# A change to a kernel

A Trainium2 kernel in raw Bass. Each change is traced through the code before it is run; then its result is given, and at the end why.

## The inputs

From the reference program:

~~~python
D_MODEL = 1024
BATCH = 1
SEQ = 1024
DEPTH = 1
HEAD_DIM = 64
SSM_WIDTH = 3 * D_MODEL // 8
FFT_WIDTH = D_MODEL // 4
ATT_WIDTH = D_MODEL - SSM_WIDTH - FFT_WIDTH
SSM_GROUP = 16
SSM_GROUPS = SSM_WIDTH // SSM_GROUP
SSM_STATE = 64
FFT_HEADS = FFT_WIDTH // HEAD_DIM
N_Q_HEADS = ATT_WIDTH // HEAD_DIM
N_KV_HEADS = 2
GQA_GROUP = N_Q_HEADS // N_KV_HEADS
KV_WIDTH = N_KV_HEADS * HEAD_DIM
IN_WIDTH = SSM_WIDTH + FFT_WIDTH + ATT_WIDTH + 2 * KV_WIDTH
WINDOW = 128
BLOCK = 128
KV_SPAN = 3 * BLOCK
D_FF = ((8 * D_MODEL // 3 + 255) // 256) * 256
DT_MIN = 1e-3
DT_MAX = 1e-1
RMS_EPS = 1e-6
NEG_INF = -1e30
PLE_DIM = 256
A_Q_HEADS = 8
A_KV_HEADS = 2
A_GROUP = A_Q_HEADS // A_KV_HEADS
A_WINDOW = 128
B_HEADS = 8
B_PATTERNS = ((128, 1), (512, 4), (2048, 16))
N_HEADS_TOTAL = A_Q_HEADS + B_HEADS
A_Q = A_Q_HEADS * HEAD_DIM
A_KV = A_KV_HEADS * HEAD_DIM
B_W = B_HEADS * HEAD_DIM
D_IN = A_Q + 2 * A_KV + 3 * B_W
D_MIX = A_Q + B_W
D_FF_2 = 2816
NUM_BUCKETS = 32
def setup_inputs(seed=0):
    out = dict(first_inputs(seed))
    for name, value in second_inputs(seed + 1).items():
        if name != "x":
            out[name + "_2"] = value
    return out
def setup_inputs(seed=0):
    import zlib
    import numpy as np
    out = dict(_drawn_inputs(seed))
    spreads = {}
    factors = {'b_ada': 2.981,
     'lam_re': 64.0,
     'log_dt': 24.352,
     'conv_b': 8.0,
     'ffn1_post_g_2': 3.534,
     'sinks_2': 8.0,
     'ffn2_pre_g_2': 3.091,
     'ffn2_post_g_2': 4.49,
     'ple_pre_g_2': 23.616,
     'lam_im': 8.0,
     'b_re': 8.0,
     'b_im': 8.0,
     'c_re': 8.0,
     'c_im': 8.0,
     'ple_post_g_2': 3.883}
    for name, (base, spread) in spreads.items():
        noise = np.random.default_rng([zlib.crc32(name.encode()), seed]).standard_normal(out[name].shape)
        drawn = base * np.exp(spread * noise) if base else spread * noise
        out[name] = __import__('jax').numpy.asarray(drawn.astype(out[name].dtype))
    for name, factor in factors.items():
        out[name] = (out[name] * factor).astype(out[name].dtype)
    return out
~~~

## The kernel

This version passes the check below. Parts that the changes do not touch are left out, as marked.

~~~python
import itertools
from contextlib import ExitStack
import concourse.bass as bass
from concourse import mybir
F32, F32R = mybir.dt.float32, mybir.dt.float32r
ACT, ALU, AX = mybir.ActivationFunctionType, mybir.AluOpType, mybir.AxisListType
P = 128
KB = 1024
SBUF0 = 16512
SEQ, D, HD = 1024, 1024, 64
KT = D // P
TT = SEQ // P
FF = 2816
FT = FF // P
CL = 2
SN = FT - CL
# ... lines 17 to 73 left out
def build(nc, t, out, last=6):
    ctx = ExitStack()
    with ctx:
# ... lines 77 to 79 left out
        def S(name):
            if name not in sems:
                sems[name] = ctx.enter_context(nc.semaphore(name))
            return sems[name]
# ... lines 84 to 130 left out
        cset = [at(f"cset{i}", [P, 2, 2, 512], F32, o * KB) for i, o in enumerate((80, 24))]
# ... lines 132 to 152 left out
        PS = ctx.enter_context(nc.psum_tensor("PS", [P, 8, 512], F32))
# ... lines 154 to 165 left out
        G_UP = [seg("up0", "pair", cols(t["w_up"]), CL)]
        G_DN = [[seg("dn0", "rows", rows(t["w_down"][0]), FT // 2) for _ in range(2)]]
        G_UP += [seg("up1", "pair", cols(t["ffn1_w_gu_2"]), CL)]
# ... lines 169 to 171 left out
        G_UP += [seg("up2", "pair", cols(t["ffn2_w_gu_2"]), CL)]
# ... lines 173 to 180 left out
        def w_view(b, kind, which):
            v = {"raw": w_raw, "hi": w_hi, "lo": w_lo}[which][b]
# ... lines 183 to 200 left out
        def stream_load(e, first, end):
            for _, kind, ap, n, g0 in segs:
                lo, hi = max(first, g0), min(end, g0 + n)
                if lo < hi:
                    repeat(e, hi - lo, NBUF, lambda i, j, turn: load_chunk(
# ... lines 206 to 292 left out
        def prep_act(e):
# ... lines 294 to 299 left out
            for a in range(2):
                for c in range(2):
                    for h in range(2):
                        r = slice(h * HD, (h + 1) * HD)
                        e.activation(bd[r, a, c, h * HD:(h + 1) * HD], PS[r, 0, (a * 2 + c) * HD:(a * 2 + c + 1) * HD],
                                     ACT.Copy, scale=1.0 / 256).then_inc(S("ff_bd"), 1)
# ... lines 306 to 374 left out
        def gates_act(e):
            e.wait_ge(S("ad_mm"), 32)
            e.activation(modr[:], PS[0:8, 0, :], ACT.Copy).then_inc(S("md2"), 1)
# ... lines 378 to 472 left out
        def chain_dve(e):
# ... lines 474 to 510 left out
            for w in (1, 2, 4):
                lo, hi = slice(1, w + 1), slice(w + 1, 2 * w + 1)
# ... lines 513 to 516 left out
                tt(pr[:, hi, :], u, v, ALU.subtract)
                tt(u, pr[:, lo, :], iw, ALU.mult)
                tt(v, pi[:, lo, :], rw, ALU.mult)
                tt(pi[:, hi, :], u, v, ALU.add)
# ... lines 521 to 654 left out
        def norm_scale_act(e, n, T):
            e.wait_ge(S("m_r"), n * 8 + T + 1)
            e.activation(xrow(n, T), norm_row(n, T), ACT.Copy, scale=stat[:, 5, T:T + 1]).then_inc(S("m_xn"), 1)
# ... lines 658 to 709 left out
        def norm_out_act(e, n, hf):
# ... lines 711 to 715 left out
            for q in range(hf * KT, hf * KT + KT):
# ... lines 717 to 719 left out
                if n > 1:
                    e.activation(HI(k, hf), src, ACT.Copy, scale=g[:, k:k + 1]).then_inc(S("ht_f"), 1)
# ... lines 722 to 743 left out
        def rows_chunk_pe(e, g, b, lhs, free, first, end, p):
            e.wait_ge(S("w_split"), g + 1)
            wh, wl = w_view(b, "rows", "hi"), w_view(b, "rows", "lo")
# ... lines 747 to 771 left out
        def down_pe(e, p):
            for grp in range(2):
# ... lines 774 to 780 left out
                evs = 6 * SN * (F_OF[p] + 1)
# ... lines 782 to 786 left out
        def split_a(e, p, grp, m, j0, act):
# ... lines 788 to 790 left out
            if act:
                g = NG_G[p][grp] + m
                wait_alone(e, S("w_used"), g - 2, S("idc"))
                e.activation(a_hi[b][:], src, ACT.Copy).then_inc(S("a_hi"), 1)
# ... lines 795 to 903 left out
        PLAIN = {1: (4, P), 2: (0, 0)}
        SUM_NO = {0: 1, 3: 2, 4: 3, 5: 4, 6: 5}
        BANK = (0, 1, 2, 3, 1, 4, 2)
        class Slots:
            def __init__(self, f):
                b = [(G_UP[f] + i) % NBUF * 16 for i in range(3)]
                at_ = [R2 + (b[p // 4] + p % 4 * 4) * KB for p in range(7)]
                self.lo = [at(f"sl{f}{p}", [P, 4, P], F32R, o) for p, o in enumerate(at_)]
                self.sum = [at(f"ss{f}{p}", [P, 4, P], F32, o) for p, o in enumerate(at_)]
                self.hi = [at(f"sh{f}{p}", [P, 4, P], F32R, o + 2 * KB) for p, o in enumerate(at_)]
                self.raw = [at(f"sr{f}{r}", [P, KT, 256], F32, R2 + (b[2] + r * 8) * KB) for r in range(2)]
            def part(self, c, k, n):
                return self.raw[c % 2][:, k:k + 4, n:n + P]
        slots = [Slots(f) for f in range(3)]
        h_part = lambda kh, hf: (hh[hf][:, 4 * kh:4 * kh + 4, :], hl1[kh][:] if hf else hl0[:, 4 * kh:4 * kh + 4, :])
        X_OF = [(x_hi[0][:], x_lo[0][:]), (x_hi[1][:], x_lo[1][:]), (x_hi[2][:], x_lo[2][:]), h_part(1, 1),
                h_part(1, 0), h_part(0, 0), h_part(0, 1)]
        def slot_free(e, f, c, p):
            if c == 0:
                e.wait_ge(S("w_used"), G_UP[f] + (1 if p < 4 else 2))
            else:
                e.wait_ge(S("s_pd"), 7 * (f * SN + c - 1) + p + 1)
        def raw_loaded(e, f, c):
            e.wait_ge(S(f"sr_ld{c % 2}"), 32 * ((f * SN + c) // 2 + 1))
        def quick_sp(e, f):
            w = (t["w_up"], t["ffn1_w_gu_2"], t["ffn2_w_gu_2"])[f]
            ap = cols(w)
            for c in range(SN):
                n = f * SN + c
                if c == 0:
                    e.wait_ge(S("w_used"), G_UP[f])
                if c > 1:
                    e.wait_ge(S("s_sum"), 5 * (n - 1))
                    e.wait_ge(S("s_op"), 7 * (n - 2) + 3)
                for h in range(2):
                    e.dma_start(slots[f].raw[c % 2][:, :, h * P:h * P + P], ap[:, :, (c + CL) * P + h * FF:(c + CL + 1) * P + h * FF])\
                     .then_inc(S(f"sr_ld{c % 2}"), 16)
            n = (f + 1) * SN
            g = G_UP[f] + CL
            e.wait_ge(S("s_sum"), 5 * n)
            e.wait_ge(S("s_op"), 7 * (n - 1) + 3)
            stream_load(e, g, g + 1)
            e.wait_ge(S("s_pd"), 7 * n - 3)
            stream_load(e, g + 1, g + 2)
            e.wait_ge(S("s_pd"), 7 * n)
        def turned_sums_pool(e, f):
            n, x0 = NORM_OF[f], XP * f
            e.wait_ge(S("ht_lo"), 16 * n + 8)
            e.wait_ge(S("ht_f"), 16 * n + 8)
            for kh in range(2):
                hi, lo = h_part(kh, 0)
                for k in range(4):
                    e.tensor_tensor(x_raw[kh][:, k, :], hi[:, k, :].bitcast(F32), lo[:, k, :].bitcast(F32), ALU.add).then_inc(S("x_p"), 1)
            for h in range(2):
                e.wait_ge(S(f"x_st{h}"), 64 * n)
            e.wait_ge(S("m_xn"), 4 * n + 4)
            e.wait_ge(S("m_xd"), 4 * n + 4)
            e.wait_ge(S("x_p"), x0 + 8)
            for k in range(4):
                e.tensor_tensor(x_sum[1][:, k, :], x_raw[1][:, k, :], x_raw[0][:, k, :], ALU.subtract).then_inc(S("x_p"), 1)
            e.wait_ge(S("x_p"), x0 + 12)
            e.tensor_copy(x_hi[1][:], x_sum[1][:]).then_inc(S("x_p"), 1)
            e.wait_ge(S("x_p"), x0 + 13)
            for k in range(4):
                e.tensor_tensor(x_lo[1][:, k, :], x_sum[1][:, k, :], x_hi[1][:, k, :].bitcast(F32), ALU.subtract).then_inc(S("x_p"), 1)
            hi, lo = h_part(0, 1)
            for k in range(4):
                e.wait_ge(S("ht_lo"), 16 * n + 9 + k)
                e.wait_ge(S("ht_f"), 16 * n + 9 + k)
                e.tensor_tensor(x_tmp[2][:, k, :], hi[:, k, :].bitcast(F32), lo[:, k, :].bitcast(F32), ALU.add).then_inc(S("x_p"), 1)
        def turned_sums_dve(e, f):
            n, c0, p0 = NORM_OF[f], 9 * f, XP * f
            for h in range(2):
                e.wait_ge(S(f"x_st{h}"), 64 * n)
            e.wait_ge(S("ht_lo"), 16 * n + 16)
            e.tensor_tensor(x_t22[:], *(v.bitcast(F32) for v in h_part(1, 1)), ALU.add).then_inc(S("x_sums"), 1)
            e.wait_ge(S("x_sums"), c0 + 1)
            e.wait_ge(S("x_p"), p0 + 4)
            e.tensor_tensor(x_sum[0][:], x_raw[0][:], x_t22[:], ALU.add).then_inc(S("x_sums"), 1)
            e.wait_ge(S("x_p"), p0 + 12)
# ... lines 984 to 995 stand in the diff
            if i > 1:
                e.wait_ge(S("w_used"), G_UP[f] + 2)
            src = x_sum[p] if i < 2 else x_raw[3 - i]
            e.activation(X_OF[p][0], src[:], ACT.Copy).then_inc(S("x_h"), 1)
        def turned_low_dve(e, f, i):
            p, _ = TURNED[i]
            e.wait_ge(S("x_h"), 4 * f + i + 1)
            src = x_sum[p] if i < 2 else x_raw[3 - i]
            e.tensor_tensor(X_OF[p][1], src[:], X_OF[p][0].bitcast(F32), ALU.subtract).then_inc(S("x_sums"), 1)
        def weight_sum_dve(e, f, c, p):
            k0, n0, k1, n1, op = SUMS[p]
            raw_loaded(e, f, c)
            slot_free(e, f, c, p)
            s = slots[f]
            e.tensor_tensor(s.sum[p][:], s.part(c, k0, n0), s.part(c, k1, n1), op).then_inc(S("s_sum"), 1)
        def weight_high(e, f, c, p):
            n, s = f * SN + c, slots[f]
            if p in SUMS:
                e.wait_ge(S("s_sum"), 5 * n + SUM_NO[p])
                src = s.sum[p][:]
            else:
# ... lines 1017 to 1035 stand in the diff
            g0, n = G_UP[f], NORM_OF[f]
            def part(u):
                b, m = (g0 + u // 2) % NBUF, u % 2
                wh, wl = w_view(b, "cols", "hi"), w_view(b, "cols", "lo")
                return lambda k: (wh[:, k, m * P:(m + 1) * P], wl[:, k, m * P:(m + 1) * P])
            first_pe(e, n, [(g0 + u // 2, part(u), "w_used" if u % 2 else None) for u in range(4)])
            s = slots[f]
            for c in range(SN):
                n = f * SN + c
                acs, evs = 4 * n, 6 * n
                for p in range(7):
                    e.wait_ge(S("s_op"), 7 * n + p + 1)
                    if c == 0:
                        if p == 0:
                            e.wait_ge(*((S("f_act"), 2 * FT + 1 + FT * (f - 1)) if f else (S("f_tap"), 2)))
                            e.wait_ge(S("x_sums"), 9 * f + 4)
                        elif p == 1:
# ... lines 1053 to 1059 stand in the diff
                            e.wait_ge(*((S("f_act"), 2 * FT + 2 + FT * (f - 1)) if f else (S("f_tap"), 6)))
                        elif p == 6:
                            e.wait_ge(S("x_sums"), 9 * f + 9)
                    elif p == 0:
                        e.wait_ge(S("s_ac"), acs - 2)
                    elif p in (1, 2, 3, 5):
                        e.wait_ge(S("s_ev"), evs - 6 + {1: 3, 2: 6, 3: 2, 5: 5}[p])
                    if p == 4:
                        e.wait_ge(S("s_ac"), acs + 3)
                    elif p == 6:
                        e.wait_ge(S("s_ac"), acs + 4)
                    xh, xl = X_OF[p]
                    for k in range(4):
                        mm = three(e, [PS[:, BANK[p], :]], (s.hi[p][:, k, :], s.lo[p][:, k, :]), [(xh[:, k, :], xl[:, k, :])],
                                   k == 0 and p not in (4, 6), k == 3, p in (1, 2, 4, 6))
                    mm.then_inc(S("s_pd"), 1)
        NORM_OF = [1, 2, 4]
        def a_store_act(e, f, i):
            e.wait_ge(S("f_out"), 3 + FT * f + i)
            e.dma_start(ad[:, :, i, :], cset[i % 2][:, 0]).then_inc(S(f"a_st{i % 2}"), 16)
        def a_back_act(e, f, piece):
            if piece == 0:
                for h in range(2):
                    e.wait_ge(S(f"a_st{h}"), 16 * (11 * f + 6))
                e.wait_ge(S("x_sums"), 9 * f + 9)
                e.dma_start(aT[:, 0, 0:12, :], ad[:, 0, 0:12, :]).then_inc(S("a_ld0"), 16)
                return
            if piece == 1:
                for h in range(2):
                    e.wait_ge(S(f"a_st{h}"), 16 * 11 * (f + 1))
                e.wait_ge(S("s_pd"), 7 * SN * (f + 1))
                e.dma_start(aT[:, 0, 12:FT, :], ad[:, 0, 12:FT, :]).then_inc(S("a_ld1"), 16)
            else:
                e.dma_start(aT[:, 1], ad[:, 1]).then_inc(S("a_ld1"), 16)
        one_of = lambda i, tap, c: vec[:, VC["conv_w"] + (2 * tap + c) * FT + i:VC["conv_w"] + (2 * tap + c) * FT + i + 1]
        bias_of = lambda i, c: vec[:, VC["conv_b"] + c * FT + i:VC["conv_b"] + c * FT + i + 1]
        def taps(f, i):
            return 4 * i
        def whole_act(e, f, i):
            o = 4 * i
            gate, val = PSr[:, o * 512:(o + 2) * 512], PSr[:, (o + 2) * 512:(o + 4) * 512]
            e.wait_ge(S("w_used"), G_UP[f] + i + 1)
            e.wait_ge(S("f_out"), i + 2 + FT * f)
            if f:
                e.activation(act1[:], gate, ACT.Silu).then_inc(S("f_act"), 1)
                return
            e.activation(act1[:], gate, ACT.Identity, scale=one_of(i, 1, 0), bias=bias_of(i, 0)).then_inc(S("f_act"), 1)
            e.activation(cset[i][:, 0].rearrange("p h n -> p (h n)"), val, ACT.Identity, scale=one_of(i, 1, 1), bias=bias_of(i, 1))\
             .then_inc(S("f_act"), 1)
        def whole_gelu_act(e, i):
            e.wait_ge(S("f_tap"), taps(0, i) + 2)
            e.activation(act1[:], act1[:], ACT.Gelu_apprx_tanh).then_inc(S("f_gelu"), 1)
        def conv_dve(e, dst, src, i, c, done):
            e.scalar_tensor_tensor(dst[:, 1:], src[:, 0:SEQ - 1], one_of(i, 0, c), dst[:, 1:], ALU.mult, ALU.add).then_inc(S("f_tap"), 1)
            e.wait_ge(S("f_tap"), done + 1)
            e.scalar_tensor_tensor(dst[:, 0:SEQ - 1], src[:, 1:], one_of(i, 2, c), dst[:, 0:SEQ - 1], ALU.mult, ALU.add)\
             .then_inc(S("f_tap"), 1)
        def whole_taps_dve(e, i, c):
            o = 4 * i + 2 * c
            e.wait_ge(S("f_act"), 2 * i + 1 + c)
            conv_dve(e, cset[i][:, 0].rearrange("p h n -> p (h n)") if c else act1, PSr[:, o * 512:(o + 2) * 512], i, c, taps(0, i) + 2 * c)
        def whole_out_dve(e, f, i):
            o = 4 * i + 2
            a = cset[i][:, 0].rearrange("p h n -> p (h n)")
            if f:
                e.wait_ge(S("f_act"), 2 * FT + 1 + FT * (f - 1) + i)
                e.tensor_tensor(a, act1[:], PSr[:, o * 512:(o + 2) * 512], ALU.mult).then_inc(S("f_out"), 1)
                return
# ... lines 1128 to 1147 stand in the diff
                bank = lambda b: PS[:, b, :]
# ... lines 1149 to 1169 stand in the diff
                    e.activation(gate, gate, ACT.Silu).then_inc(S("f_act"), 1)
                else:
                    e.wait_ge(S("f_out"), i + 2)
                    e.activation(act1[:], gate, ACT.Identity, scale=one_of(i, 1, 0), bias=bias_of(i, 0)).then_inc(S("f_act"), 1)
                    e.wait_ge(S("f_tap"), taps(f, i) + 2)
                    e.activation(act1[:], act1[:], ACT.Gelu_apprx_tanh).then_inc(S("f_gelu"), 1)
                ahead(4)
                ahead(5)
                if i == FT - 1:
                    e.wait_ge(S("a_ld0"), 16 * (f + 1))
                    e.wait_ge(S("s_pd"), 7 * n + 6)
                    split_a(e, P_OF[f], 0, 0, 0, True)
                if not f:
                    e.wait_ge(S("s_ev"), 6 * n + 6)
                    e.activation(gate, val, ACT.Identity, scale=one_of(i, 1, 1), bias=bias_of(i, 1)).then_inc(S("f_act"), 1)
                ahead(6)
            split_a(e, P_OF[f], 0, 1, 1, True)
            a_store_act(e, f, FT - 1)
            split_a(e, P_OF[f], 0, 2, 2, True)
        def up_dve(e, f):
            turned_sums_dve(e, f)
# ... lines 1191 to 1196 stand in the diff
                weight_sum_dve(e, f, 0, 5)
# ... lines 1198 to 1211 stand in the diff
                turned_low_dve(e, f, 3)
            for i in range(CL, FT):
                c = i - CL
                n = f * SN + c
                s = cset[i % 2]
                def evict(out, b, op):
                    e.tensor_tensor(out, out, PS[:, b, :], op).then_inc(S("s_ev"), 1)
                def ahead(p):
                    if c + 1 < SN:
                        weight_sum_dve(e, f, c + 1, p)
                gate, val = (s[:, j].rearrange("p h n -> p (h n)") for j in range(2))
                ahead(0)
                e.wait_ge(S("s_pd"), 7 * n + 4)
                e.wait_ge(S("s_ac"), 4 * n + 4)
                evict(s[:, 0, 1], 3, ALU.add)
                evict(s[:, 0, 0], 3, ALU.subtract)
                ahead(3)
                e.wait_ge(S("s_pd"), 7 * n + 5)
                e.wait_ge(S("s_ev"), 6 * n + 2)
                evict(s[:, 0, 0], 1, ALU.add)
                ahead(4)
                if not f:
                    e.wait_ge(S("f_act"), 2 * i + 1)
                    conv_dve(e, act1, gate, i, 0, taps(f, i))
                e.wait_ge(S("s_pd"), 7 * n + 6)
                evict(s[:, 1, 0], 4, ALU.add)
                evict(s[:, 1, 1], 4, ALU.subtract)
                ahead(5)
                if i == FT - 1:
                    split_a(e, P_OF[f], 0, 0, 0, False)
                e.wait_ge(S("s_pd"), 7 * n + 7)
                e.wait_ge(S("s_ev"), 6 * n + 5)
                evict(s[:, 1, 1], 2, ALU.add)
                ahead(6)
                if f:
                    e.wait_ge(S("f_act"), 2 * FT + 1 + FT * (f - 1) + i)
                    e.wait_ge(S("s_ev"), 6 * n + 6)
                    e.tensor_tensor(gate, gate, val, ALU.mult).then_inc(S("f_out"), 1)
                else:
                    e.wait_ge(S("f_act"), 2 * i + 2)
                    conv_dve(e, gate, val, i, 1, taps(f, i) + 2)
                    e.wait_ge(S("f_gelu"), i + 1)
                    e.wait_ge(S("f_tap"), taps(f, i) + 4)
                    e.tensor_tensor(gate, act1[:], gate, ALU.mult).then_inc(S("f_out"), 1)
            split_a(e, P_OF[f], 0, 1, 1, False)
        fT = at("fT", [P, 2, SEQ], F32, 52 * KB)
        zh = [at(f"zh{i}", [P, SEQ], F32R, i * 4 * KB) for i in range(2)]
        zl = [at(f"zl{i}", [P, SEQ], F32R, 8 * KB + i * 4 * KB) for i in range(2)]
        zv = at("zv", [P, SEQ], F32, 16 * KB)
        vbias = at("vbias", [P, 640], F32, 20 * KB)
        Z1 = [(0, "u", 0, P, 0, 0, 0), (0, "u", P, P, 0, 0, 1), (1, "u", 0, P, 0, 0, 2), (1, "f", P, P, 0, 0, 0),
              (2, "f", 0, P, 0, 0, 1), (2, "q", P, P, 0, 0, 0), (4, "p", 0, P, 0, 0, 0), (3, "q", 0, P, 0, 0, 1),
              (4, "p", 0, P, 0, 0, 1), (3, "q", P, P, 0, 0, 2), (4, "k", 0, P, 0, 0, 3), (4, "v", P, P, 0, 8, 0)]
        u_tr = at("u_tr", [P, 3, CH, NCH], F32, 16 * KB)
        Z2 = [(0, "q", 0, P, 0, 0, 0), (0, "q", P, P, 0, 0, 1), (1, "q", 0, P, 0, 0, 2), (1, "q", P, P, 0, 0, 3),
              (2, "k", 0, P, 0, 0, 4), (2, "v", P, P, 0, 8, 0)]
        Z2 += [(3 + r // 2, "q" if r < 4 else "k", r % 2 * P, P, 0, 0, 5 + r) for r in range(8)]
        Z2 += [(7 + c, "v", 0, 256, 4 * h, 4, P + 256 * c) for c in range(2) for h in range(2)]
        ZS = [(Z1, G_Z1), (Z2, G_Z2)]
        Z_TO_DRAM = [[w for w, s in enumerate(slots) if s[1] in "qkv"] for slots, _ in ZS]
        def z_slots(z):
            slots, _ = ZS[z]
            own = [[w for w, s in enumerate(slots_) if s[1] != "p"] for slots_, _ in ZS]
            last = lambda k, w: max(x for x in own[k] if ZS[k][0][x][0] == ZS[k][0][w][0]) == w
            inner = sum(not last(k, w) for k in range(z) for w in own[k])
            kept = sum(len(Z_TO_DRAM[k]) for k in range(z))
            for w, s in enumerate(slots):
                end = s[1] != "p" and last(z, w)
                yield w, s, end, inner, kept
                inner += s[1] != "p" and not end
                kept += s[1] in "qkv"
        def z_count(z, w, kinds):
            return sum(1 for k, s in enumerate(ZS[z][0]) if k < w and s[1] in kinds)
        def z_freed(e, z, w):
            kind = ZS[z][0][w][1]
            if kind in "uf":
                e.wait_ge(S("z_uf"), z_count(z, w + 1, "uf"))
            elif kind == "p":
                e.wait_ge(S("pw_ev"), z_count(z, w + 1, "p") + 1)
            elif z and kind == "v":
# ... lines 1292 to 1297 left out
        def z_pe(e, z):
            slots, g0 = ZS[z]
            n = 0 if z == 0 else 3
            def part(c, c0, width):
                b = (g0 + c) % NBUF
                wh, wl = w_view(b, "cols", "hi"), w_view(b, "cols", "lo")
# ... lines 1304 to 1306 left out
            for w, (c, kind, c0, width, t0, nt, to), end, _, _ in z_slots(z):
# ... lines 1308 to 1315 left out
                wh, wl = w_view(b, "cols", "hi"), w_view(b, "cols", "lo")
# ... lines 1317 to 1351 left out
        def z_act(e, z):
# ... lines 1353 to 1356 left out
            for w, (c, kind, c0, width, t0, nt, to), end, inner, q in z_slots(z):
# ... lines 1358 to 1365 left out
                if kind == "u":
                    e.activation(u_tr[:, to], src.rearrange("p (n t) -> p t n", t=CH), ACT.Copy).then_inc(S("z_uf"), 1)
                    e.wait_ge(S("z_uf"), to + 1)
                    e.dma_start(ud[to * P:(to + 1) * P], u_tr[:, to]).then_inc(S("u_st"), 16)
                elif kind == "f":
                    e.activation(fT[:, to, :], src, ACT.Copy).then_inc(S("z_uf"), 1)
# ... lines 1372 to 1378 left out
        def z_dve(e, z):
            if z:
                e.wait_ge(S("vr_ld"), 16 * N_VR + 32)
            for w, (c, kind, c0, width, t0, nt, to), end, inner, q in z_slots(z):
# ... lines 1383 to 1394 left out
                hi = zh[q % 2][:].bitcast(F32)
                if z and kind == "v":
# ... lines 1397 to 1402 left out
                    e.tensor_tensor(zl[q % 2][:], zv[:], hi, ALU.subtract).then_inc(S("z_lo"), 1)
                    continue
                e.wait_ge(S("z_hi"), q + 1)
                e.scalar_tensor_tensor(zl[q % 2][:], src, z_bias(z, kind, to), hi, ALU.add, ALU.subtract)\
# ... lines 1407 to 1432 left out
        def fft_pe(e):
# ... lines 1434 to 1454 left out
            for m in range(2):
# ... lines 1456 to 1458 left out
                wh, wl = w_view(b, "rows", "hi"), w_view(b, "rows", "lo")
                for kk in range(2):
                    T = 2 * m + kk
                    for c in (1, 0):
                        for a in range(2):
                            cs = slice(a * 256 + c * P, a * 256 + (c + 1) * P)
                            hi, lo = (v[:, T].rearrange("p a n -> p (a n)")[:, cs] for v in (fp_hi, fp_lo))
                            w = slice(c * 512, (c + 1) * 512)
                            mm = three(e, [PS[:, 2 * c + a, :]], (hi, lo), [(wh[:, kk, w], wl[:, kk, w])], T == 0, T == 3 and c == 1)
# ... lines 1468 to 1476 left out
        def fft_act(e):
            for T in range(5):
# ... lines 1479 to 1483 left out
                if T < 4:
                    e.activation(fp_hi[:, T, :, :].rearrange("p a n -> p (a n)"), PS[:, 4 + T, :], ACT.Copy).then_inc(S("ff_hi"), 1)
                else:
                    e.activation(row_hi[:], PS[0:1, 0, 0:2 * P], ACT.Copy).then_inc(S("ff_hi"), 1)
            e.wait_ge(S("ff_ld"), 80)
            e.activation(altc[:], altc_raw[:], ACT.Copy).then_inc(S("ff_hi"), 1)
            e.activation(altr[:], altr_raw[:], ACT.Copy).then_inc(S("ff_hi"), 1)
            e.wait_ge(S("ff_p"), 6)
            e.activation(yf[:, :, 512:513], PS[:, 4, 0:4].rearrange("p (a o) -> p a o", o=2)[:, :, 0:1], ACT.Copy).then_inc(S("ff_hi"), 1)
            e.wait_ge(S("ff_o"), 1)
            e.activation(os_[:], PS[:, 2:4, :], ACT.Copy).then_inc(S("ff_hi"), 1)
            for hf in range(2):
                e.wait_ge(S("ff_fold"), 3 + hf + 1)
                e.wait_ge(S("ff_hi"), 8)
                e.activation(hh[hf][:, 3:5, :], yf[:, :, hf * 512:hf * 512 + 512], ACT.Copy).then_inc(S("ff_hi"), 1)
# ... lines 1499 to 1545 left out
        def rotations_dve(e):
# ... lines 1547 to 1555 left out
            def times(t_, k, lo, n, hi):
                ta.settle()
                x, y = t_[:, :, :, hi:hi + n], turn_y[:, :, :, 0:n]
# ... lines 1559 to 1609 left out
        def g_scaled_act(e, i):
            for d in range(2):
                q = PRD + 1 if d == 0 else PR
                for g in range(GSUB):
                    r = d * G + i * GSUB + g
                    for k in range(CH):
                        op = e.activation(gs_[:, :, d, g, k * GC:(k + 1) * GC], bb[:, :, r, :], ACT.Copy, scale=stn[:, q + k, r:r + 1])
# ... lines 1617 to 1688 left out
        def gated_act(e, q):
            m, hf = q // 2, q % 2
            e.wait_ge(S("gl_y"), m + 1)
            e.activation(HI(m, hf), sig[:, m, hf * 512:hf * 512 + 512], ACT.Copy).then_inc(S("gl_h"), 1)
        def ssm_pe(e):
# ... lines 1694 to 1748 left out
            wh, wl = w_view(g % NBUF, "glu", "hi"), w_view(g % NBUF, "glu", "lo")
# ... lines 1750 to 1768 left out
        def ssm_act(e):
            def kernel_(i):
                e.wait_ge(S("ss_k"), i + 1)
                wait(e, S("kd"), 16 * i)
                e.activation(ksb[:, :, 0:240], PS[0:GC, 1:3, :].rearrange("p b (g n) -> p (b g) n", n=256)[:, :, 0:240],
                             ACT.Copy).then_inc(S("ss_kc"), 1)
            def states(i):
                for h in range(2):
                    e.wait_ge(S("ss_gp"), 2 * i + h + 1)
                    e.activation(gT[h][:].rearrange("p d g n -> p (d g n)"), PSr[:, (2 + h) * SEQ:(3 + h) * SEQ], ACT.Copy)\
# ... lines 1779 to 1794 left out
            for m, hf in YH_ORDER:
# ... lines 1796 to 1799 left out
                e.activation(half(HI(m, hf)), y_half(m, hf), ACT.Copy).then_inc(S("ss_yh"), 1)
# ... lines 1801 to 1903 left out
        def tab_act(e, q):
            k, c, c1 = PIECES[q]
            e.wait_ge(S("tb_mm"), q + 1)
            e.activation(tst[k][:, c:c1], PS[0:16, 2 + q % 2, 0:c1 - c], ACT.Copy, scale=8.0).then_inc(S("tb_ev"), 1)
# ... lines 1908 to 2062 left out
        def att_act(e, s, a):
            n, g_ = s.h0 * TT, s.h0 * 2
            def high(m):
# ... lines 2066 to 2069 left out
                for q, c0, c1 in chunks:
                    e.wait_ge(S("at_tr"), s.ch0 + q + 1)
                    e.activation(a.ph[m // 4 % 2][:, c0 - kb0:c1 - kb0, b % 4 * P:(b % 4 + 1) * P],
                                 PS[:, TURN_BANK[q % 3], 0:(c1 - c0) * P].rearrange("p (k n) -> p k n", n=P), ACT.Copy)\
                     .then_inc(S("at_hi"), 1)
            def y_part(g):
# ... lines 2076 to 2079 left out
                e.activation(a.t[g % 2][r], PS[o, 6, :], ACT.Copy).then_inc(S("at_yp"), 1)
            def y_high(g):
                d = s.units[4 * g][0]
                e.wait_ge(S("at_ad"), g_ + g + 1)
                e.activation(HI(d.slot, g % 2), a.t[g % 2][:], ACT.Copy).then_inc(S("at_yh"), 1)
# ... lines 2085 to 2189 left out
        def ple_turned_act(e):
            e.wait_ge(S("pl_t"), 1)
            e.activation(p_hi[:].rearrange("p k n -> p (k n)"), PSr[:, 2048:4096], ACT.Copy).then_inc(S("pl_hi"), 1)
# ... lines 2193 to 2196 left out
        def ple_pe(e):
# ... lines 2198 to 2200 left out
            def gate_tiles(m, tiles):
# ... lines 2202 to 2204 left out
                wh, wl = w_view(g % NBUF, "rows", "hi"), w_view(g % NBUF, "rows", "lo")
# ... lines 2206 to 2255 left out
        with nc.Block() as block:
            @block.sync
            def _(e):
# ... lines 2259 to 2265 left out
                stream_load(e, G_OUT1[0] + 2, G_UP[0] + CL)
                quick_sp(e, 0)
                stream_load(e, G_UP[0] + CL + 2, G_UP[1] + CL)
                quick_sp(e, 1)
                stream_load(e, G_UP[1] + CL + 2, G_Z2 + 9)
# ... lines 2271 to 2274 left out
                stream_load(e, G_OUT2[0] + 2, G_UP[2] + CL)
                quick_sp(e, 2)
                stream_load(e, G_UP[2] + CL + 2, G_DN[2][1] + NBUF)
# ... lines 2278 to 2282 left out
            def _(e):
# ... lines 2284 to 2287 left out
                stream_split(e, G_OUT1[0] + 2, G_UP[0] + CL)
                turned_sums_pool(e, 0)
                quick_pool(e, 0)
                stream_split(e, G_UP[0] + CL, G_UP[1] + CL)
                turned_sums_pool(e, 1)
                quick_pool(e, 1)
                stream_split(e, G_UP[1] + CL, G_OUT2[0] + 2)
                att_pool(e, att_ab, mem_ab)
                stream_split(e, G_OUT2[0] + 2, G_UP[2] + CL)
                turned_sums_pool(e, 2)
                quick_pool(e, 2)
                stream_split(e, G_UP[2] + CL, g_end)
# ... lines 2300 to 2410 left out
~~~

## The check

Each version is built for the chip and then run in the instruction-level simulator with its race detector on. The run must end, and the outputs must be finite and agree with the reference within bounds. A version can fail by a data race, a semaphore race, a deadlock, NaN or inf, wrong values, a read of memory that it has not written, or a refusal by the build. The simulator fills memory that was never written with NaN and refuses most reads of bytes that still belong to an earlier tile.

## Change 1, to the kernel above

~~~diff
--- before.py
+++ after.py
@@ -984,12 +984,15 @@
             e.tensor_tensor(x_raw[1][:], x_raw[1][:], x_t22[:], ALU.add).then_inc(S("x_sums"), 1)
             weight_sum_dve(e, f, 0, 0)
             turned_low_dve(e, f, 0)
+            if not f:
+                whole_taps_dve(e, 0, 0)
             e.wait_ge(S("x_p"), p0 + 21)
             e.tensor_tensor(x_sum[2][:], x_tmp[2][:], x_t22[:], ALU.subtract).then_inc(S("x_sums"), 1)
+            weight_sum_dve(e, f, 0, 3)
+        def turned_last_dve(e, f):
             e.tensor_tensor(x_raw[0][:], x_raw[0][:], x_tmp[2][:], ALU.add).then_inc(S("x_sums"), 1)
-            weight_sum_dve(e, f, 0, 3)
-        XP = 28
-        TURNED = ((0, 2), (2, 6), (4, 3), (6, 6))
+        XP = 21
+        TURNED = ((0, 2), (2, 5), (4, 3), (6, 7))
         def turned_high_act(e, f, i):
             p, need = TURNED[i]
             e.wait_ge(S("x_sums"), 9 * f + need)
@@ -1017,19 +1020,12 @@
                 raw_loaded(e, f, c)
                 slot_free(e, f, c, p)
                 src = s.part(c, *PLAIN[p])
-            if c == 0:
-                e.tensor_copy(s.hi[p][:], src).then_inc(S("x_p"), 1)
-            else:
-                e.activation(s.hi[p][:], src, ACT.Copy).then_inc(S("s_hi"), 1)
+            e.activation(s.hi[p][:], src, ACT.Copy).then_inc(S("s_hi"), 1)
         def quick_pool(e, f):
             s = slots[f]
             for c in range(SN):
                 for p in range(7):
-                    if c == 0:
-                        weight_high(e, f, c, p)
-                        e.wait_ge(S("x_p"), XP * f + 22 + p)
-                    else:
-                        e.wait_ge(S("s_hi"), 7 * (f * (SN - 1) + c - 1) + p + 1)
+                    e.wait_ge(S("s_hi"), 7 * (f * SN + c) + p + 1)
                     src = s.sum[p][:] if p in SUMS else s.part(c, *PLAIN[p])
                     e.tensor_tensor(s.lo[p][:], src, s.hi[p][:].bitcast(F32), ALU.subtract).then_inc(S("s_op"), 1)
         def up_pe(e, f):
@@ -1053,7 +1049,7 @@
                             e.wait_ge(S("x_p"), XP * f + 17)
                         elif p == 2:
                             e.wait_ge(*((S("f_out"), 3 + FT * f) if f else (S("f_tap"), 4)))
-                            e.wait_ge(S("x_sums"), 9 * f + 7)
+                            e.wait_ge(S("x_sums"), 9 * f + 6)
                         elif p == 4:
                             e.wait_ge(S("x_sums"), 9 * f + 8)
                         elif p == 5:
@@ -1128,20 +1124,39 @@
             e.wait_ge(S("f_gelu"), i + 1)
             e.wait_ge(S("f_tap"), taps(f, i) + 4)
             e.tensor_tensor(a, act1[:], a, ALU.mult).then_inc(S("f_out"), 1)
+        def copies_act(e, f, i):
+            n, s = f * SN + i - CL, cset[i % 2]
+            e.wait_ge(S(f"a_st{i % 2}"), 16 * (11 * f + i // 2))
+            e.wait_ge(S("s_pd"), 7 * n + 1)
+            e.activation(s[:, 0, 0], PS[:, 0, :], ACT.Copy).then_inc(S("s_ac"), 1)
+            e.activation(s[:, 1, 1], PS[:, 0, :], ACT.Copy).then_inc(S("s_ac"), 1)
+            e.wait_ge(S("s_pd"), 7 * n + 2)
+            e.activation(s[:, 1, 0], PS[:, 1, :], ACT.Copy).then_inc(S("s_ac"), 1)
+            e.wait_ge(S("s_pd"), 7 * n + 3)
+            e.activation(s[:, 0, 1], PS[:, 2, :], ACT.Copy).then_inc(S("s_ac"), 1)
         def up_act(e, f):
             for h in range(2):
                 e.wait_ge(S(f"x_st{h}"), 64 * NORM_OF[f])
             turned_high_act(e, f, 0)
+            weight_high(e, f, 0, 0)
+            weight_high(e, f, 0, 1)
             whole_act(e, f, 0)
+            weight_high(e, f, 0, 2)
             turned_high_act(e, f, 1)
+            weight_high(e, f, 0, 3)
             if not f:
                 whole_gelu_act(e, 0)
             turned_high_act(e, f, 2)
             whole_act(e, f, 1)
+            weight_high(e, f, 0, 4)
             a_store_act(e, f, 0)
+            copies_act(e, f, CL)
+            weight_high(e, f, 0, 5)
             if not f:
                 whole_gelu_act(e, 1)
+            weight_high(e, f, 0, 6)
             turned_high_act(e, f, 3)
+            a_store_act(e, f, 1)
             for i in range(CL, FT):
                 n = f * SN + i - CL
                 s = cset[i % 2]
@@ -1149,21 +1164,13 @@
                 def ahead(p):
                     if i + 1 < FT:
                         weight_high(e, f, i + 1 - CL, p)
-                e.wait_ge(S("s_pd"), 7 * n + 1)
-                e.wait_ge(S(f"a_st{i % 2}"), 16 * (11 * f + i // 2))
-                e.activation(s[:, 0, 0], bank(0), ACT.Copy).then_inc(S("s_ac"), 1)
-                e.activation(s[:, 1, 1], bank(0), ACT.Copy).then_inc(S("s_ac"), 1)
-                ahead(0)
-                e.wait_ge(S("s_pd"), 7 * n + 2)
-                e.activation(s[:, 1, 0], bank(1), ACT.Copy).then_inc(S("s_ac"), 1)
-                ahead(1)
-                e.wait_ge(S("s_pd"), 7 * n + 3)
-                e.activation(s[:, 0, 1], bank(2), ACT.Copy).then_inc(S("s_ac"), 1)
-                ahead(2)
-                a_store_act(e, f, i - 1)
+                if i > CL:
+                    copies_act(e, f, i)
+                    a_store_act(e, f, i - 1)
+                for p in range(4):
+                    ahead(p)
                 if i == 14:
                     a_back_act(e, f, 0)
-                ahead(3)
                 e.wait_ge(S("s_ev"), 6 * n + 3)
                 gate, val = (s[:, j].rearrange("p h n -> p (h n)") for j in range(2))
                 if f:
@@ -1191,6 +1198,7 @@
             if f:
                 whole_out_dve(e, f, 0)
                 turned_low_dve(e, f, 1)
+                turned_last_dve(e, f)
                 weight_sum_dve(e, f, 0, 4)
                 turned_low_dve(e, f, 2)
                 whole_out_dve(e, f, 1)
@@ -1198,14 +1206,14 @@
                 weight_sum_dve(e, f, 0, 6)
                 turned_low_dve(e, f, 3)
             else:
-                whole_taps_dve(e, 0, 0)
                 whole_taps_dve(e, 0, 1)
                 turned_low_dve(e, f, 1)
                 whole_out_dve(e, f, 0)
+                turned_last_dve(e, f)
                 weight_sum_dve(e, f, 0, 4)
                 turned_low_dve(e, f, 2)
+                weight_sum_dve(e, f, 0, 5)
                 whole_taps_dve(e, 1, 0)
-                weight_sum_dve(e, f, 0, 5)
                 whole_taps_dve(e, 1, 1)
                 whole_out_dve(e, f, 1)
                 weight_sum_dve(e, f, 0, 6)
~~~

### Trace

1. Hunks in order.
(a) `turned_sums_dve`: `whole_taps_dve(e, 0, 0)` moves in for f=0, `weight_sum_dve(e, f, 0, 3)` moves ahead of the `x_raw[0]` add, and that add becomes `turned_last_dve`. `XP` goes 28 to 21; `TURNED` needs become 2, 5, 3, 7.
(b) `weight_high` always uses ACT and `s_hi`; `quick_pool` only waits on `s_hi` and subtracts.
(c) PE p=2 waits `x_sums` 9f+6.
(d) `copies_act` is split out; `up_act` gets seven `weight_high` calls for c=0, early copies of chunk CL, and an early store of i=1.
(e) The ACT loop does its copies first, then four `ahead` calls.
(f) `up_dve` places `turned_last_dve` after `turned_low_dve(e, f, 1)`; for f=0, sum 5 goes before `whole_taps_dve(e, 1, 0)`.

2. `x_p`. `turned_sums_pool` increments 8+4+1+4+4 = 21 times. The seven Pool copies, which made 28, are gone. With XP=21, `x0 + 8`, `x0 + 12`, `x0 + 13`, `p0 + 21` and PE's `XP * f + 17` (the end of `x_lo[1]`) match for f=0, 1, 2.

3. `x_sums`. The new DVE order is x_t22 1, x_sum[0] 2, x_raw[1] 3, low0 4, x_sum[2] 5, low1 6, x_raw[0] 7, low2 8, low3 9. `TURNED` reads x_sum[0] at 2, x_sum[2] at 5, x_raw[1] at 3, x_raw[0] at 7: each need is the count of its producer. PE p=0 waits 4, p=2 waits 6, p=4 waits 8, p=6 waits 9, each its own low part. The f stride stays nine.

4. `s_sum`. `SUM_NO` wants order 0, 3, 4, 5, 6. DVE issues 0 and 3 in `turned_sums_dve`, then 4, 5, 6 in both branches. For f=0, 5 precedes both taps of i=1 and 6 follows `whole_out_dve(e, f, 1)`. The order holds.

5. `s_hi`. ACT now makes all seven per chunk, in order 0..6: c=0 before the loop, c+1 through `ahead(0..3)`, 4, 5, 6. The last i makes none. That is 7·SN = 140 per f, so `7 * (f * SN + c) + p + 1` gives 1 for f=0, c=0, 8 for c=1 and 141 for f=1, c=0. Any other reader of `s_hi` is in left-out lines; none is printed.

6. Slot bytes. `s.lo` and `s.sum` share an address. Pool writes lo only after `s_hi`, so ACT's read of the sum is finished. For p=1, 2 ACT itself calls `raw_loaded` and `slot_free`; for the sums, DVE waited `slot_free` and ACT follows through `s_sum`. SP reloads raw for c>1 behind `5 * (n - 1)` sums and `7 * (n - 2) + 3` lows; the third low follows ACT's second plain read. No reader of raw is left out.

7. Deadlock for f=0? ACT: high0 (x_sums 2), high parts 0 and 1, `whole_act` 0. DVE reaches `whole_taps_dve(e, 0, 0)` after sum 0 and low0, which need only high0; it waits `f_act` 1, which ACT gives without needing DVE further. Then high1 needs x_sums 5 and high part 3 needs sum 3, both reached. Gelu 0 needs f_tap 2. `whole_act` 1 needs f_out 3; DVE gets there through taps(0,1), low1 (high1 done) and `f_gelu` 1. High part 4 needs sum 4, next after `turned_last_dve`.

8. `copies_act(e, 0, 2)` needs a_st0 = 16, issued just before, and s_pd 1, 2, 3. PE needs s_op 1..3 (s_hi 1..3 given), f_tap 2 and 4, x_sums 4 and 6, x_p 17: all reached. High part 5 needs sum 5, which now stands before taps(1,0) and after low2; high2 is already issued. Gelu 1 needs f_tap 6, taps(1,0). High part 6 needs sum 6 after `whole_out_dve` 1, which needs f_gelu 2, given. High3 needs 7. No cycle appears. With sum 5 after the taps the chain would hold as well.

9. f=1. DVE: whole_out 0 on f_act 45, low1, last, sum 4, low2, whole_out 1, sums 5 and 6, low3. ACT: Silu 0 is 45, `whole_act` 1 waits f_out 25 (whole_out 0), copies wait PE p=2 on f_out 25 and x_sums 15. low3 awaits high3, which follows high part 6 and so sum 6. It runs out cleanly.

10. Loop. i=3: `copies_act` waits a_st1 16·(11f+1), met by the store of 1 before the loop; then the store of 2. i=4 needs store 2, issued at i=3. At i=21 the wait is 11f+10, stores 1..19; store 20 follows and 21 comes after the loop. `ahead(0..3)` need s_pd 7n+1..4 and DVE's evictions of bank 3, which need s_ac 4n+4, now all given earlier. At i=14 `a_back_act` wants six stores of each parity; stores to 13 are issued.

11. PSUM. Early copies read banks 0, 1, 2 while DVE may read banks 4–7 in the taps of i=1. PE p=4 on bank 1 waits s_ac 3, p=6 on bank 2 waits s_ac 4, p=5 on bank 4 waits f_tap 6 (or the second Silu). By the Trainium skill's PSUM page two engines collide only in the same bank and quadrant; each reuse is behind a wait.

12. Do the early copies hit `cset[0][:, 1]` while x_raw[0] is still to be read by high3 and low3? The allocation of x_raw is left out. In the earlier order low3 was likewise not before the two bank 0 copies (they waited only s_pd 1 and a_st0, with no wait on count 9), so overlap with `cset[0][:, 1, 1]` would already have raced; the copy into `cset[0][:, 1, 0]` stood behind `ahead(0)`, whose sum DVE makes after low3, so overlap there stays open. Part [:, 0] is covered by the a_st0 wait.

13. `turned_last_dve` now reads x_tmp[2] after high1 and low1 write x_hi[2] and x_lo[2]. Earlier high1 waited 6, one above its producer, so x_tmp[2] was dead by then. If x_tmp[2] shares bytes with x_hi[2] or x_lo[2], this races or gives wrong values. The addresses are in left-out lines; under the printed names the buffers are distinct, so nothing printed shows a fault, but it stays open.

14. Operands: an ACT Copy from F32 SBUF to F32R is the form already used for c>0, so it is legal.

15. Forecast: all counts and chains close. The riskiest access is the late read of x_tmp[2] in `turned_last_dve`; its data is closed by `e.wait_ge(S("x_p"), p0 + 21)`, while its address against x_hi[2] cannot be checked. A pass is expected, with a data race as the main alternative.

Verdict before the run: it passes the check (chance of passing: 60 in 100).

### Result

The version read memory that it had not written, or went out of bounds.

~~~text
RuntimeError: Attempt to read data for sbuf tensor x_tmp2_92 (id: 49) accessed memory that's potentially conflicting with
  - x_hi2_86 (line 78, 
~~~

## Trying a fix

Step 13 left this open. `x_tmp2_92` (id 49) is `x_tmp[2]`, read late in `turned_last_dve`; `x_hi2_86` is `x_hi[2]`, written by `turned_high_act(e, f, 1)`. The bytes likely overlap. Line 78 belongs to `x_hi2_86`; the list is cut there.

~~~diff
--- before.py
+++ after.py
@@ -990,8 +990,7 @@
             e.tensor_tensor(x_sum[2][:], x_tmp[2][:], x_t22[:], ALU.subtract).then_inc(S("x_sums"), 1)
             weight_sum_dve(e, f, 0, 3)
-        def turned_last_dve(e, f):
             e.tensor_tensor(x_raw[0][:], x_raw[0][:], x_tmp[2][:], ALU.add).then_inc(S("x_sums"), 1)
         XP = 21
-        TURNED = ((0, 2), (2, 5), (4, 3), (6, 7))
+        TURNED = ((0, 2), (2, 6), (4, 3), (6, 6))
         def turned_high_act(e, f, i):
             p, need = TURNED[i]
@@ -1050,5 +1049,5 @@
                         elif p == 2:
                             e.wait_ge(*((S("f_out"), 3 + FT * f) if f else (S("f_tap"), 4)))
-                            e.wait_ge(S("x_sums"), 9 * f + 6)
+                            e.wait_ge(S("x_sums"), 9 * f + 7)
                         elif p == 4:
                             e.wait_ge(S("x_sums"), 9 * f + 8)
@@ -1199,5 +1198,4 @@
                 whole_out_dve(e, f, 0)
                 turned_low_dve(e, f, 1)
-                turned_last_dve(e, f)
                 weight_sum_dve(e, f, 0, 4)
                 turned_low_dve(e, f, 2)
@@ -1210,5 +1208,4 @@
                 turned_low_dve(e, f, 1)
                 whole_out_dve(e, f, 0)
-                turned_last_dve(e, f)
                 weight_sum_dve(e, f, 0, 4)
                 turned_low_dve(e, f, 2)
~~~

The last read of `x_tmp[2]` is again `x_sums` 9f+6, and high 1 waits for it. Low 1 becomes count 7, which PE p=2 awaits; lows 2 and 3 stay 8 and 9. Sum 3 keeps its earlier place, and the move to ACT and the early copies stay. No wait cycle appears. The remaining risk is a hidden overlap between the early `cset[0]` copies and a buffer whose address is left out. Chance of passing: 85 in 100.

The patched version passed the check.

The run confirms that the order is enough: the last read of `x_tmp[2]` finishes before high 1 may write. It does not show how far the bytes overlap: both addresses stand in left-out lines, and the overlap is taken from the message. The patched version was not run on a chip. The patch cures the fault. It gives up the deferred `x_raw[0]` add, so high 1 waits for that add again, and keeps the rest of the change. Sum 3 stays ahead of that add, where change 1 put it; before the change it followed the add. No other printed place needs mending.

## Why change 1 failed

The rule is that an instruction may overwrite bytes only after the last read of the contents they hold, under whatever buffer name that read is made. A wait for the writer's own source need not supply that order.

Before the change the `x_raw[0]` add was count 6, directly after `x_sum[2]`, and the entry `(2, 6)` made ACT wait for both reads. With `(2, 5)` the add always follows the overwrite: `turned_low_dve(e, f, 1)`, issued ahead of it on DVE, waits for the `x_h` count that the overwrite raises.

On a chip, not run, the add would take bytes of the new high part for the sum. That `x_raw[0]` feeds `X_OF[6]`, so the products would be wrong and no error is to be expected.

The trace in hindsight. Step 13 found the right access and left it open, yet the forecast was a pass. It observed that "Earlier high1 waited 6, one above its producer, so x_tmp[2] was dead by then", but concluded that "under the printed names the buffers are distinct". Distinct names do not show distinct bytes: `Slots` gives `self.lo` and `self.sum` the same offsets, as step 6 itself used.

The old needs were 2, 6, 3, 6 against producer counts 2, 5, 3, 6. Only the second had a spare count, which was the clue that it guarded something other than its source. The counts of step 3 hold, but a need equal to its producer's count orders nothing that DVE does after the producer, and the last read of the destination's old contents may be there.

Step 15 called the late read's "data" closed by the `x_p` wait. That wait orders the fill of the buffer before the read; it does nothing about a later writer of the same bytes. Step 15 also named a data race as the main alternative, but `x_h` fixes the order, so this is an ordered read of overwritten bytes.

To carry over. When a change lowers a semaphore wait or moves a read later, check whether the wait still covers the last read of the contents that the waiting instruction overwrites; different tensor names do not show different addresses.
